# A change to a kernel

A Trainium2 kernel in raw Bass. Each change is traced through the code before it is run; then its result is given, and at the end why.

## The inputs

From the reference program:

~~~python
D_MODEL = 1024
BATCH = 1
SEQ = 512
DEPTH = 1
CHUNK = 64
Q_BLOCK = 128
HEAD_DIM = 64
H_FOX = 8
H_CHK = 8
W_FOX = H_FOX * HEAD_DIM
W_CHK = H_CHK * HEAD_DIM
LEFT_CHUNKS = 8
MAX_REL = 128
N_REL = 2 * MAX_REL + 1
N_BRANCH = 2
D_FF = 4 * D_MODEL
EPS = 1e-6
NEG = -1e30
N_IN = 3 * W_FOX + H_FOX + 3 * W_CHK + N_BRANCH * D_MODEL
SPLITS = tuple(np.cumsum([W_FOX, W_FOX, W_FOX, H_FOX, W_CHK, W_CHK, W_CHK]).tolist())
DEPTH_2 = 2
N_EVEN = (DEPTH_2 + 1) // 2
N_ODD = DEPTH_2 // 2
DN_ALPHA = (2.0 * DEPTH_2) ** 0.25
DN_BETA = (8.0 * DEPTH_2) ** -0.25
LN_EPS = 1e-5
RMS_EPS = 1e-6
GLA_HEADS = 4
GLA_DK = 64
GLA_DV = 128
GLA_GATE_RANK = 16
GLA_TAU = 16.0
GLA_QK = GLA_HEADS * GLA_DK
GLA_V = GLA_HEADS * GLA_DV
GLA_SPLITS = (GLA_QK, GLA_QK, GLA_V, GLA_V, GLA_GATE_RANK)
GLA_IN = sum(GLA_SPLITS)
GLA_OFFSETS = tuple(int(o) for o in np.cumsum(GLA_SPLITS)[:-1])
RW_HEADS = 8
RW_N = 64
RW_W = RW_HEADS * RW_N
RW_DECAY_RANK = 64
RW_A_RANK = 64
RW_GATE_RANK = 160
def setup_inputs(seed=0):
    out = dict(first_inputs(seed))
    for name, value in second_inputs(seed + 1).items():
        if name != "x":
            out[name + "_2"] = value
    return out
def setup_inputs(seed=0):
    import zlib
    import numpy as np
    out = dict(_drawn_inputs(seed))
    spreads = {}
    factors = {'norm1': 7.732,
     'norm2': 3.188,
     'gla_gate_b_2': 7.721,
     'gla_norm_g_2': 8.0,
     'rwkv_w2_2': 2.979,
     'rwkv_a0_2': 8.0,
     'rwkv_k_k_2': 8.0,
     'rwkv_k_a_2': 8.0,
     'rwkv_r_k_2': 3.261,
     'rwkv_ln_g_2': 8.0,
     'rwkv_ln_b_2': 8.0,
     'mla_q_norm_g_2': 8.0,
     'mla_w_q_b_2': 3.131,
     'mla_kv_norm_g_2': 8.0}
    for name, (base, spread) in spreads.items():
        noise = np.random.default_rng([zlib.crc32(name.encode()), seed]).standard_normal(out[name].shape)
        drawn = base * np.exp(spread * noise) if base else spread * noise
        out[name] = __import__('jax').numpy.asarray(drawn.astype(out[name].dtype))
    for name, factor in factors.items():
        out[name] = (out[name] * factor).astype(out[name].dtype)
    return out
~~~

## The kernel

This version passes the check below. Parts that the changes do not touch are left out, as marked.

~~~python
import math
from contextlib import ExitStack
import numpy as np
import concourse.bass as bass
from concourse import mybir
F32 = mybir.dt.float32
F32R = mybir.dt.float32r
BF16 = mybir.dt.bfloat16
I32 = mybir.dt.int32
ACT = mybir.ActivationFunctionType
ALU = mybir.AluOpType
AX = mybir.AxisListType
P = 128
T = 512
D = 1024
KD = D // P
NT = T // P
HD = 64
# ... lines 19 to 28 left out
class Signal:
    def __init__(self, sem):
        self.sem, self.base = sem, 0
    def at(self, n):
        return self.sem, n + self.base
class Chain:
    def __init__(self, eng, signal, before=0):
        self.eng, self.counter, self.before, self.n = eng, signal, before, 0
    def link(self, instruction):
        self.n += 1
        instruction.then_inc(self.counter.sem, 1)
        self.eng.wait_ge(*self.counter.at(self.n + self.before))
class Core:
    def __init__(self, nc, ctx):
        self.nc, self.ctx, self.counters, self.stage_no, self.named = nc, ctx, {}, 0, 0
    def sb(self, ctx, name, shape, dtype=F32, side="left"):
        return ctx.enter_context(self.nc.sbuf_tensor(f"{name}_{self.stage_no}", shape, dtype, side=side))
# ... lines 46 to 60 left out
def spread(ap, count, axis=1):
    shape = list(ap.shape)
    shape.insert(axis, count)
    return ap.unsqueeze(axis).broadcast_to(shape)
# ... lines 65 to 68 left out
def constants(core, A):
    nc, ctx = core.nc, core.ctx
    core.x = core.sb(ctx, "x", [P, KD, T])
    core.ident = core.sb(ctx, "ident", [P, P])
    core.ones = core.sb(ctx, "ones", [P, 32])
    core.mean_ones = core.sb(ctx, "mean_ones", [P, P])
    core.head_ones = core.sb(ctx, "head_ones", [P, P])
# ... lines 76 to 86 stand in the diff
               ("k_a", A["rwkv_k_a_2"][0]), ("r_k", A["rwkv_r_k_2"][0].rearrange("h n -> (h n)")),
               ("rln_g", A["rwkv_ln_g_2"][0]), ("rln_b", A["rwkv_ln_b_2"][0]),
               ("mu", A["rwkv_mu_2"][0][0:14 * P]), ("mu_tail", A["rwkv_mu_2"][0][RW_IN - P:RW_IN]),
               ("q_g", A["mla_q_norm_g_2"][0]), ("kv_g", A["mla_kv_norm_g_2"][0])]
    for layer in range(2):
        for half in range(2):
# ... lines 93 to 95 left out
    for name, src in vectors:
# ... lines 97 to 101 left out
    core.places, core.row_tiles = places, -(-at // P)
    core.vec = core.sb(ctx, "vec", [P, core.row_tiles * P])
    core.v = {name: core.vec[:, at:at + n] for name, _, at, n in places}
def make_masks(core, e, chain):
# ... lines 106 to 115 left out
    chain.link(e.affine_select(out=core.causal_mask[:, T - P:T], in_=core.causal_mask[:, T - P:T],
                               compare_op=ALU.is_ge, fill=MASKED, base=0,
                               pattern=[[-1, P]], channel_multiplier=1))
# ... lines 119 to 123 left out
    chain.link(e.affine_select(out=core.in_chunk[:, :, :], in_=core.in_chunk[:, :, :],
                               compare_op=ALU.is_ge, fill=0.0, base=0,
                               pattern=[[-C32, CPT], [0, HD]], channel_multiplier=1))
    chain.link(e.affine_select(out=core.in_chunk[:, :, :], in_=core.in_chunk[:, :, :],
                               compare_op=ALU.is_ge, fill=0.0, base=C32 - 1,
                               pattern=[[C32, CPT], [0, HD]], channel_multiplier=-1))
    chain.link(e.memset(core.pick_pair_head[:, :, :], 0.0))
# ... lines 131 to 143 stand in the diff
class Span:
    def __init__(self, signal, n):
        self.sem, self.before = signal.sem, signal.base
        signal.base += n
# ... lines 148 to 169 left out
        S, (_, (_, a22)) = self.pair.seven.S, self.pair.blocks()
# ... lines 171 to 178 left out
class Weights:
# ... lines 180 to 193 left out
        load.before, self.users[room] = self.users.get(room), load
        self.loads.append(load)
        return load
    def add(self, kt, tiles, pieces, width=P):
        load = self.add_load(kt, pieces, width, self.singles % self.LOADS)
        self.singles += 1
        part = Part(self, len(self.parts), kt * tiles * width, load)
        load.freed = [self.lo.at(part.g + 1)]
        self.parts.append(part)
        return part
# ... lines 204 to 223 left out
    def load(self, e, n):
# ... lines 225 to 228 left out
        if load.chunks == 2:
# ... lines 230 to 232 left out
            for half, dst in enumerate(load.pair.seven.extra):
                e.dma_start(dst.rearrange("p (k n) -> p k n", n=P), src[:, kt // 2 * half:kt // 2 * (half + 1), :])                 .then_inc(self.landed[load.room].sem, 16)
            return
        for k0, kt, at, width, src in load.pieces:
            t, col = divmod(at, load.width)
            first = t * load.kt * load.width
            dst = self.raw_of(load)[:, first:first + load.kt * load.width].rearrange("p (k n) -> p k n", n=load.width)
            dst = dst[:, k0:k0 + kt, col:col + width]
            if src.shape[-1] < width:
                dst = dst.rearrange("p k (h n) -> p (k h) n", n=src.shape[-1])
            e.dma_start(dst, src).then_inc(self.landed[load.room].sem, 16)
# ... lines 244 to 259 left out
        last = u % self.group == self.group - 1 or u == self.tiles - 1
# ... lines 261 to 297 left out
    def __init__(self, job, u, cols, group=1):
        self.job, self.u, self.cols, self.group = job, u, cols, group
# ... lines 300 to 302 left out
class Gemm:
    BANKS, FEW = 6, 2
    def __init__(self, core, ctx, jobs, norms=(), first_parts=9, slots=5, few_banks=None, bank=None, given=0, few_first=None,
                 pair=None, ahead=None, home=None):
        self.core, self.ctx, self.weights, self.jobs, self.early = core, ctx, core.weights, jobs, first_parts
# ... lines 308 to 336 left out
        self.bank = bank or [core.ps(ctx, f"acc{r}", [P, T]) for r in range(self.BANKS)]
        few, before = False, {}
# ... lines 339 to 421 left out
        for at, src in part.sources():
# ... lines 423 to 428 left out
        for at, src in part.sources():
# ... lines 430 to 557 left out
class SevenProducts(Hook):
    def __init__(self, core, g, jobs, norm, high_at, low_at, sums_at, made_at, extra, extra_free, splits, free=None,
                 high_free=None):
        self.core, self.g, self.w, self.norm, self.splits, self.free = core, g, core.weights, norm, splits, free
# ... lines 562 to 567 left out
        self.S = core.alias(name("s"), [P, 4 * T], F32, sums_at)
# ... lines 569 to 582 left out
        core, half, w = self.core, T // 2, self.w
# ... lines 584 to 603 left out
        before = None
# ... lines 605 to 627 left out
        w, g, i, half = self.w, self.g, s.pair.i, T // 2
# ... lines 629 to 631 left out
        step = 0
# ... lines 633 to 672 left out
    def scalar_pair(self, e, s):
# ... lines 674 to 677 left out
        e.activation(self.kept[:, :], self.halves(s.banks[0])[0], ACT.Copy).then_inc(w.kept.sem, 1)
        for old in s.carried + s.pair.parts[0:1 if s.last else 2]:
            for part in g.next_of(old):
                g.split_high(e, part)
    def scalar_after(self, e, n):
        for k, after in enumerate(self.splits):
            if n == after:
# ... lines 685 to 687 left out
                e.activation(self.hi[:, k, :, :], self.t[:, k, :, :], ACT.Copy).then_inc(self.t_hi.sem, 1)
    def vector_pair(self, e, s):
# ... lines 690 to 693 left out
        for old in s.carried[:1]:
# ... lines 695 to 702 left out
        e.tensor_tensor(z[:, 0:3:2, :], p2_p6, spread(self.kept[:, :], 2), ALU.add).then_inc(w.added.sem, 1)
        for old in s.carried[1:]:
# ... lines 705 to 708 left out
        e.tensor_tensor(z[:, 3:5, :], p5_p7, spread(z[:, 2, :], 2), ALU.add).then_inc(w.added.sem, 1)
# ... lines 710 to 713 left out
        for old in (a,) if s.last else (a, b):
# ... lines 715 to 722 left out
        for k, after in enumerate(self.splits):
# ... lines 724 to 733 left out
class Keep(Epilogue):
    DVE_TAKES = (0, 0)
    def __init__(self, dst, func=None, scale=1.0):
        self.dst, self.func, self.scale = dst, func or ACT.Copy, scale
# ... lines 738 to 741 left out
    def scalar(self, e, g, s):
        e.wait_ge(*g.finished(s))
        e.activation(self.dst(s.u)[:, s.cols], s.acc, self.func, scale=self.scale).then_inc(g.act.sem, 1)
# ... lines 745 to 754 left out
    def __init__(self, dst, share, shift, first=0):
        self.dst, self.share, self.shift, self.shifted = dst, share, shift, shift.shifted
# ... lines 757 to 784 left out
    def __init__(self, core, alpha=1.0, x_ready=always):
# ... lines 786 to 877 left out
    def __init__(self, core, src, high, low, after=(-1,) * KD):
        self.src, self.high, self.low, self.after = src, high, low, after
# ... lines 880 to 882 left out
        for k, after in enumerate(self.after):
# ... lines 884 to 886 left out
        for k, after in enumerate(self.after):
# ... lines 888 to 897 left out
        self.tile, self.func, self.after = tile, func, after
        self.done = Span(core.sig("through"), len(after))
    def scalar_after(self, e, n):
        for k, after in enumerate(self.after):
# ... lines 902 to 907 left out
        self.k, self.cols, self.h, self.after, self.before = k, cols, h, after, before
class Norm(Hook):
    RING, LATE_SQUARES = T * 4, False
    def __init__(self, core, src, n, squares, high=None, low=None, in_place=True, g=None, b=None, eps=0.0, features=D,
                 spans=HALVES, level=(-1, -1), root=(0, 0), scale=(-1, -1), ready=None, readers=(), lane=0, free=None, free_bank=None):
        self.core, self.src, self.n, self.high, self.low, self.in_place = core, src, n, high, low, in_place
# ... lines 914 to 924 left out
        self.rooted, self.spread = Span(core.sig("norm_rooted"), H), Span(core.sig("norm_spread"), H)
# ... lines 926 to 948 left out
        bank, at = (self.core.stat_bank[h], T // 2) if self.H == 2 else (self.core.stat_bank[1], 0)
# ... lines 950 to 993 left out
    def level(self, e, h):
        e.wait_ge(*self.summed.at(self.last_of[h] + 1))
        sums, level, at = self.sums_of(h), self.stat_of(h, 0), h * self.quarter
        if self.early:
            e.tensor_scalar(level, self.early_sums()[:, at:at + self.quarter], self.eps * self.features, None,
                            ALU.add).then_inc(self.added.sem, 1)
            e.wait_ge(*self.added.at(h + 1))
            e.tensor_tensor(level, level, sums, ALU.add).then_inc(self.levelled.sem, 1)
        else:
            e.tensor_scalar(level, sums, 1.0 / self.features, self.eps, ALU.mult, ALU.add).then_inc(self.levelled.sem, 1)
        e.wait_ge(*self.levelled.at(h + 1))
        e.reciprocal(self.stat_of(h, 1), self.stat_of(h, 0)).then_inc(self.inverted.sem, 1)
    def scale(self, e, h, k):
        n = h * self.n + k
        x, root = self.src(k)[:, self.spans[h]], self.root_of(h)
# ... lines 1009 to 1062 left out
    def __init__(self, core, mean=(0, 0), centre=(-1, -1), **kinds):
# ... lines 1064 to 1130 left out
def norm_space(core, ctx, layer_norms=True, at=None, bank=None):
# ... lines 1132 to 1137 left out
    core.norm_squares = buffer("norm_squares", [P, Norm.RING])
    core.norm_stat = buffer("norm_stat", [P, 2, 3, P])
    if layer_norms:
        core.norm_total = buffer("norm_total", [P, T])
    else:
        core.norm_y = buffer("norm_y", [P, 4, T // 2])
    core.stat_bank = bank or [core.ps(ctx, f"norm_bank{n}", [P, T]) for n in range(2)]
# ... lines 1145 to 1163 left out
def ln_between(core, g, name, before, layer, half):
# ... lines 1165 to 1168 left out
    return LayerNorm(core, squares=squares, mean=(a + 1.5, head + 0.5), centre=(a, b), level=(a + 1, b),
                     root=(a + 4.25, head + 3.25), scale=([(b - 1, 0, 4), (b, 4, KD)], b), **kinds)
WINDOW = 2 * P
class Start(Hook):
    EARLY, LATE = (0, 1), (2, 3)
    def __init__(self, core, ctx, A, x_tok_at, scratch_at, bank):
        self.core, self.source, self.bank = core, A["x"][0].rearrange("(t p) d -> t p d", p=P), bank
        self.x_tok = core.alias("x_tok", [P, NT, D], F32, x_tok_at)
        self.rows = core.alias("rows", [P, core.row_tiles, P], F32, scratch_at)
# ... lines 1178 to 1180 left out
        self.sums, self.root, self.eps = core.sb(ctx, "start_sums", [P, NT]), core.sb(ctx, "start_root", [P, NT]), core.sb(ctx, "start_eps", [P, 1])
        self.inverse, self.inverted = core.sb(ctx, "start_inverse", [P, NT]), Span(core.sig("start_inverted"), NT)
# ... lines 1183 to 1199 left out
        core, weights = self.core, self.core.weights
# ... lines 1201 to 1206 left out
        for _, src, at, n in core.places:
            e.dma_start(self.rows[at % P:at % P + n, at // P, :], src.rearrange("(k p) -> k p", p=P))\
             .then_inc(self.loaded_rows.sem, 16)
    def gpsimd_first(self, e):
        core, g = self.core, self.gemm
        chain = Chain(e, self.masks)
        e.memset(self.eps[:, :], 1e-6).then_inc(self.eps_there.sem, 1)
        chain.link(e.memset(core.ident[:, :], 0.0))
        chain.link(e.affine_select(out=core.ident[:, :], in_=core.ident[:, :], compare_op=ALU.not_equal,
                                   fill=1.0, base=0, pattern=[[-1, P]], channel_multiplier=1))
        core.n_ident = chain.n
# ... lines 1218 to 1220 left out
        core.n_masks = chain.n
# ... lines 1222 to 1252 left out
        for half in range(2):
# ... lines 1254 to 1282 left out
    def keep(self, e, t):
        e.wait_ge(*self.turned_x.at(t + 1))
        for half in range(2):
            e.tensor_copy(self.core.x[:, 4 * half:4 * half + 4, t * P:(t + 1) * P],
                          self.raw_banks(t)[half][:, :].rearrange("p (k f) -> p k f", f=P)).then_inc(self.kept_x.sem, 1)
# ... lines 1288 to 1322 left out
class PairAttention(Hook):
    SCALE = 1
    def __init__(self, core, bank, places, queries, keys, values, out, added, ready, before=None, apart=False, turn=2,
                 split=None):
# ... lines 1327 to 1422 left out
    def scale(self, e, n):
        keys, inverse = self.unit(n)[2], self.inverse[:, n % 4:n % 4 + 1]
        e.wait_ge(*self.exped.at(n + 1))
        e.reciprocal(inverse, self.sums[:, n % 4:n % 4 + 1]).then_inc(self.inverted.sem, 1)
# ... lines 1427 to 1471 left out
class MixSplit:
# ... lines 1473 to 1476 left out
    def scalar_step(self, e, m):
        for k, step in enumerate(self.steps):
            if m == step:
# ... lines 1480 to 1482 left out
                e.activation(self.high(k), self.src(k), ACT.Copy).then_inc(self.hi.sem, 1)
# ... lines 1484 to 1488 left out
    def high_of_bank(self, e, r, bank):
        e.activation(self.high(r), bank[:, :], ACT.Copy).then_inc(self.hi.sem, 1)
# ... lines 1491 to 1545 left out
class Relative(Hook):
# ... lines 1547 to 1557 left out
    def gpsimd(self, e):
# ... lines 1559 to 1573 left out
        e.tensor_tensor(near[:, :, WINDOW - P:WINDOW], near[:, :, WINDOW - P:WINDOW],
                        spread(self.core.chunk_mask[:, :], H), ALU.add).then_inc(self.made.sem, 1)
class Rope(Hook):
# ... lines 1577 to 1589 left out
    def add(self, x, swapped, there, behind, places, scale=1.0):
        n = len(self.tiles)
        counts = [Span(self.core.sig("rope_swapped"), 32), Span(self.core.sig("rope_turned"), 3 if behind is not None else 3 * NT),
                  Span(self.core.sig("rope_placed"), 16 * len(places))]
        self.tiles.append((x, swapped, there, behind, places, scale, counts))
        return n
# ... lines 1596 to 1606 left out
    def place(self, e, n):
        x, _, _, behind, places, _, (_, turned, placed) = self.tiles[n]
        e.wait_ge(*turned.at(3 if behind is not None else 3 * NT))
        for rows, dst in places:
            e.dma_start(dst, x[rows, :]).then_inc(placed.sem, 16)
# ... lines 1612 to 1630 left out
    def gpsimd(self, e):
# ... lines 1632 to 1634 left out
        for rows, dst in places:
            e.dma_start(dst, x[rows, :]).then_inc(placed.sem, 16)
# ... lines 1637 to 1708 left out
    def mark(self, instruction, name):
        assert self.names[self.marked] == name, (self.names[self.marked], name)
        self.marked += 1
        instruction.then_inc(self.counter.sem, 1)
# ... lines 1713 to 1720 left out
    def mark(self, instruction, name):
        self.marked += 1
        assert self.index[name] == self.marked, (name, self.marked)
        instruction.then_inc(self.sem, 1)
    def of(self, name):
        return self.at(self.index[name])
GLA_HEADS, GLA_RANK, GLA_EXP = 4, 16, 40.0
class Gla(Hook):
# ... lines 1729 to 1766 left out
    def now(self, a, b, place):
# ... lines 1768 to 1805 left out
    def turn_keys(self, e, p):
        e.wait_ge(*self.dve.of(f"kx{p}"))
# ... lines 1808 to 1822 left out
    def updates(self, e, t):
        e.wait_ge(*self.values_there)
        for p in range(2):
            e.wait_ge(*self.pool.of(f"kx{p}{t}"))
# ... lines 1827 to 1887 left out
    def decay_sums(self, e, p):
# ... lines 1889 to 1893 left out
        e.wait_ge(*dve.of(f"scan{p}"))
# ... lines 1895 to 1931 left out
    def normalize(self, e, t):
        dve, heads = self.dve, lambda ap: ap.rearrange("p (h f) -> p h f", h=GLA_HEADS)
        total, var, inverse, root = (self.stat[:, t, n, :] for n in range(4))
# ... lines 1935 to 1947 left out
        e.wait_ge(*self.act.of(f"root{t}"))
        dve.mark(e.tensor_tensor(heads(self.y[:, :]), heads(self.y[:, :]), spread(root, P, 2), ALU.mult), f"normed{t}")
    def keep(self, e, t):
        e.wait_ge(*self.pe.of(f"Y{t}"))
        for half in range(2):
            self.dve.mark(e.tensor_scalar(self.o[:, 2 * half:2 * half + 2, t * P:(t + 1) * P],
                                          self.bank[half][:, 2 * P:4 * P].rearrange("p (h n) -> p h n", h=2),
                                          self.core.v["gla_g"][:, 0:1], None, ALU.mult), f"out{'ab'[half]}{t}")
# ... lines 1956 to 1990 left out
    def roots(self, e, t):
# ... lines 1992 to 1998 left out
        e.wait_ge(*self.dve.of(f"inverse{t}"))
        act.mark(e.activation(self.stat[:, t, 3, :], self.stat[:, t, 2, :], ACT.Sqrt), f"root{t}")
class LowRank(Hook):
# ... lines 2002 to 2011 left out
    def gpsimd(self, e):
        w2, a2, g2 = self.sources
        e.wait_ge(*self.free)
        for dst, src in ((self.wa[0:HD, :], w2), (self.wa[HD:P, :], a2), (self.g2[:, :], g2[0:P]),
                         (self.g2_tail[:, :], g2[P:P + 32])):
            e.dma_start(dst, src).then_inc(self.loaded.sem, 16)
RW_DECAY, RW_GN_EPS = 0.6065306597126334, 64e-5
def rwkv_chunks_stage(core, rw, decay, rate, gate, o, o_at, G, F, at):
    nc = core.nc
    J, PAIRS4 = range(2), 4
    both = lambda *names: [f"{s}{j}" for j in J for s in names]
    each = lambda s: [f"{s}{ch}" for ch in range(CPT)]
    def in_order(*pieces, first=(), second=()):
        steps = [[f"{name}.{n + ahead}" for ahead, names in pieces if 0 <= n + ahead < PAIRS4 for name in names]
# ... lines 2026 to 2044 stand in the diff
    pool_names = in_order((2, ["cx", "kh"]), (0, ["shifted", "gated", "gate", "q_decayed", "G_decayed"]),
                          first=["cx.0", "kh.0"])
    fills = [name for name in pe_names if name.split(".")[0] not in ("NORM", "ROOT", "BONUS")]
    number = {name: n for n, name in enumerate(fills)}
    BANKS = 7
    with ExitStack() as c:
        norm = core.sb(c, "rw_norm", [P, 3, P])
        Ms = [[core.sb(c, f"rw_M{j}{s}", [P, NT, HD]) for s in range(2)] for j in J]
# ... lines 2053 to 2057 left out
        cw, cx, En, Ew, t_sq = (here(f"rw_{s}", [P, T]) for s in ("cw", "cx", "En", "Ew", "sq"))
        kk, k2 = (core.sb(c, f"rw_{s}", [P, T])[:, :] for s in ("kk", "k2"))
        low = core.sb(c, "rw_low", [P, 3, T])
        wa, g2, g2_tail, loaded = core.low_rank.wa, core.low_rank.g2, core.low_rank.g2_tail, core.low_rank.loaded
        bh, kh = ([here(f"rw_{s}{n}", [P, T]) for n in range(2)] for s in ("bh", "kh"))
# ... lines 2063 to 2068 left out
        TXs = [[[core.sb(c, f"rw_TX{n}{j}{s}", [P, NT, 2, HD]) for s in range(2)] for j in J] for n in range(2)]
# ... lines 2070 to 2073 left out
        pe, pool = Named(core.sig("rw_pe"), pe_names), Named(core.sig("rw_pool"), pool_names)
        block = c.enter_context(nc.Block())
        def bank_of(name):
            return bank[number[name] % BANKS]
        def tiles4(name):
            return bank_of(name)[:, :].rearrange("p (t f) -> p t f", t=NT)
        def own(name, n=0, width=1):
# ... lines 2081 to 2094 stand in the diff
        @block.gpsimd
        def _(e):
            def decays(p):
                e.wait_ge(*dve.of(f"scan.{p}"))
                pool.mark(e.tensor_tensor(cx[:, :], cw[:, :], decay[:, p, :], ALU.subtract), f"cx.{p}")
            def keys(p):
                e.wait_ge(*dve.of(f"kx.{p}"))
                e.wait_ge(*act.of(f"En.{p}"))
                if p >= 2:
                    e.wait_ge(*pe.of(f"TV.{p - 2}"))
                pool.mark(e.tensor_tensor(kh[p % 2][:, :], k2, En[:, :], ALU.mult), f"kh.{p}")
            def decayed(p):
                e.wait_ge(*dve.of(f"Q.{p}"))
# ... lines 2108 to 2116 left out
            def gates(p):
                out = o[:, o_at + p, :]
                e.wait_ge(*dve.of(f"BONUS.{p}"))
                pool.mark(e.tensor_scalar(out, out, core.v["rln_b"][:, p:p + 1], None, ALU.add), f"shifted.{p}")
                e.wait_ge(*pool.of(f"shifted.{p}"))
                e.wait_ge(*act.of(f"LG.{p}"))
# ... lines 2123 to 2134 left out
            over_steps(step)
        @block.tensor
        def _(e):
# ... lines 2138 to 2144 stand in the diff
                    e.wait_ge(*need)
                pe.mark(emit(bank_of(name)), name)
            def fill_both(s, p, tiles, out, lhsT, rhs):
# ... lines 2148 to 2155 left out
            def over_halves(lhsT, rhs, width):
                def emit(b):
                    for t in range(NT):
                        for half in range(2):
                            rows = slice(HD * half, HD * half + HD)
                            last = e.matmul(b[rows, t * width:(t + 1) * width], lhsT[rows, t, :], rhs[rows, t],
                                            start=True, stop=True)
                    return last
                return emit
# ... lines 2165 to 2182 left out
            def norm_sums(p):
                if p:
                    e.wait_ge(*dve.of(f"BONUS.{p - 1}"))
                e.wait_ge(*act.of(f"sq.{p}"))
# ... lines 2187 to 2190 left out
            def norm_roots(p):
                e.wait_ge(*act.of(f"root.{p}"))
# ... lines 2193 to 2203 left out
            def gates(p):
# ... lines 2205 to 2208 left out
                fill(f"LG.{p}", emit, act.of("sig14"))
            def chunk_products(p):
                e.wait_ge(*dve.of(f"bh.{p}"))
                for j in J:
# ... lines 2213 to 2244 stand in the diff
                if s == "BA":
                    fill_both("BA", p, range(NT), lambda b, t: b[:, t * P:(t + 1) * P], lambda rows, c: lhsT[rows, c],
                              lambda rows, c: cols[rows, 1, c])
# ... lines 2248 to 2263 left out
            def values(p):
                e.wait_ge(*act.of(f"TV.{p}"))
# ... lines 2266 to 2344 left out
            norm_sums(0)
            norm_roots(0)
            over_steps(step)
# ... lines 2348 to 2354 stand in the diff
                e.wait_ge(*act.of(f"LA.{p}"))
                if p:
                    e.wait_ge(*pool.of(f"kh.{p - 1}"))
                dve.mark(ts(k2, rate[:, p, :], -1.0, core.v["k_a"][:, p:p + 1], ALU.add, ALU.mult), f"t.{p}")
            def key_products(p):
                e.wait_ge(*dve.of(f"t.{p}"))
                dve.mark(stt(out=k2, in0=k2, scalar=1.0, in1=rw[:, 4 + p, :], op0=ALU.add, op1=ALU.mult), f"kx.{p}")
# ... lines 2362 to 2364 left out
            def last_decays(p):
                e.wait_ge(*act.of(f"Ew.{p}"))
                dve.mark(e.tensor_copy(last_w[:, p, :], Ew[:, C32 - 1:T:C32]), f"last.{p}")
            def key_norm(p):
                e.wait_ge(*pe.of(f"NORM.{p}"))
                dve.mark(ts(norm[:, 0, :], ready_bank[:, 0:P], 1e-24, None, ALU.max), f"NORM.{p}")
                e.wait_ge(*dve.of(f"NORM.{p}"))
                dve.mark(e.reciprocal(norm[:, 1, :], norm[:, 0, :]), f"inverse.{p}")
            def keys(p):
                e.wait_ge(*pe.of(f"ROOT.{p}"))
                dve.mark(tt(kk, kk, ready_bank[:, :], ALU.mult), f"kk.{p}")
                e.wait_ge(*act.of(f"Ex.{p}"))
                e.wait_ge(*dve.of(f"kk.{p}"))
# ... lines 2378 to 2381 left out
                e.wait_ge(*act.of(f"En.{p}"))
                e.wait_ge(*dve.of(f"bb.{p}"))
                dve.mark(tt(bh[p % 2][:, :], kk, En[:, :], ALU.mult), f"bh.{p}")
            def queries(p):
                dve.mark(stt(out=t_sq[:, :], in0=rw[:, p, :], scalar=core.v["r_k"][:, p:p + 1], in1=k2, op0=ALU.mult,
                             op1=ALU.mult), f"rk.{p}")
                dve.mark(tt(ar[p % 2][:, 1, :], rw[:, p, :], Ew[:, :], ALU.mult), f"rh.{p}")
            def bonus(p):
                e.wait_ge(*pe.of(f"BONUS.{p}"))
                dve.mark(tt(o[:, o_at + p, :], ready_bank[:, :], rw[:, 8 + p, :], ALU.mult), f"BONUS.{p}")
            def matrices(p):
# ... lines 2393 to 2422 stand in the diff
                    dve.mark(tt(ba[j][:, :, :], tiles4(f"BA{j}.{p}"), spread(core.tri[:, 1, :], NT), ALU.mult), f"BA{j}.{p}")
            def key_masks(p, half):
                for j in J:
                    name = f"KA{'ab'[half]}{j}.{p}"
                    e.wait_ge(*pe.of(name))
                    dve.mark(tt(ka[j][:, 2 * half:2 * half + 2, :, :].rearrange("p t a f -> p t (a f)"),
                                bank_of(name)[:, :].rearrange("p (t f) -> p t f", t=2),
                                spread(core.tri[:, 0:2, :].rearrange("p a f -> p (a f)"), 2), ALU.mult), name)
            def keep_queries(p):
                e.wait_ge(*pe.of(f"Q.{p}"))
# ... lines 2433 to 2440 left out
            def step(pair):
# ... lines 2442 to 2455 left out
                if chain is not None:
                    level(chain, 2)
# ... lines 2458 to 2460 left out
                if chain is not None:
                    level(chain, 4)
                if ahead is not None:
# ... lines 2464 to 2470 stand in the diff
                    keys(ahead)
# ... lines 2472 to 2478 stand in the diff
            keys_alone(0)
            key_norm(0)
            decays(0)
# ... lines 2482 to 2488 left out
        def _(e):
            def keep(name, dst, src):
                e.wait_ge(*pe.of(name))
# ... lines 2492 to 2499 stand in the diff
                    act.mark(e.activation(dst[:, p, :], bank_of(f"{s}.{p}")[:, :], ACT.Sigmoid, bias=core.v[bias][:, p:p + 1]),
                             f"{s}.{p}")
            def squares(p):
                if p:
                    e.wait_ge(*pe.of(f"BONUS.{p - 1}"))
                e.wait_ge(*dve.of(f"kk0.{p}"))
                act.mark(e.activation(t_sq[:, :], kk, ACT.Square), f"sq.{p}")
            def exponentials(p):
# ... lines 2508 to 2510 left out
                e.wait_ge(*dve.of(f"scan.{p}"))
# ... lines 2512 to 2515 left out
            def root(p):
                e.wait_ge(*dve.of(f"inverse.{p}"))
                act.mark(e.activation(norm[:, 2, :], norm[:, 1, :], ACT.Sqrt), f"root.{p}")
            def begin(p):
                e.wait_ge(*pe.of(f"TA.{p}"))
# ... lines 2521 to 2536 left out
            def step(pair):
# ... lines 2538 to 2546 left out
                if chain is not None:
                    powers(chain, 4, 0)
                if tail is not None:
                    values(tail)
                if ahead is not None:
                    exponentials(ahead)
                if chain is not None:
                    powers(chain, 8, 1)
# ... lines 2555 to 2562 stand in the diff
                    finish(tail)
                else:
                    act.mark(e.activation(low[:, 1, :], rw[:, 13, :], ACT.Sigmoid), "sig13")
                    act.mark(e.activation(low[0:32, 2, :], rw[96:P, 14, :], ACT.Sigmoid), "sig14")
# ... lines 2567 to 2575 left out
class States(Hook):
    ROOM = 3
    CENTRE, VAR, ROOT = (0.75, 1.75, 2.75, 3.75), (1.25, 2.25, 3.25, 4.25), (3.5, 4.0, 4.75, 5.5)
    def __init__(self, core, o, y, q, G, S, gate, squares, stat, early, bank):
# ... lines 2580 to 2586 left out
        level = lambda t: [f"var{t}", f"inverse{t}"]
# ... lines 2588 to 2639 left out
    def tensor(self, e, a, b):
# ... lines 2641 to 2648 left out
        for t in range(NT):
            if a <= self.VAR[t] < b:
                e.wait_ge(*self.act.of(f"sq{t}"))
# ... lines 2652 to 2657 left out
        for t in range(NT):
            if a <= self.ROOT[t] < b:
                e.wait_ge(*self.act.of(f"root{t}"))
# ... lines 2661 to 2675 left out
    def level(self, e, t):
        e.wait_ge(*self.pe.of(f"var{t}"))
        self.dve.mark(e.tensor_scalar(self.stat_of(0, t), self.stat_bank[:, 0:P], 1.0 / HD, RW_GN_EPS, ALU.mult, ALU.add),
                      f"var{t}")
        e.wait_ge(*self.dve.of(f"var{t}"))
        self.dve.mark(e.reciprocal(self.stat_of(1, t), self.stat_of(0, t)), f"inverse{t}")
    def finish(self, e, t):
        y, out = self.tile(self.y, t), self.o[:, 4:8, t * P:(t + 1) * P]
        e.wait_ge(*self.pe.of(f"root{t}"))
# ... lines 2685 to 2760 left out
    def root(self, e, t):
        e.wait_ge(*self.dve.of(f"inverse{t}"))
# ... lines 2763 to 2822 left out
    def add(name, tiles, kt, pieces, group=1):
        jobs[name] = Job(w, name, tiles, kt, pieces, group)
# ... lines 2825 to 2946 left out
def mix_and_ffn(core, ctx, A, o, o_at, wide, wide_at):
# ... lines 2948 to 2969 left out
    J["branch"].bind(lambda s, k: (hid_hi[:, 4 * (s.u % 2) + k, :], hid_lo[:, 4 * (s.u % 2) + k, :]), branch_ready,
                     GatedSum(wide, y, tile_of(core.AH), tile_of(core.AL), sigmoids.wait))
# ... lines 2972 to 3038 left out
def even_out_to_end(core, ctx, A, o, o_at, out):
# ... lines 3040 to 3051 left out
    wide = core.wide
# ... lines 3053 to 3097 left out
    kv_norm = Norm(core, tile_of(o, 6), 2, [Square(k, WHOLE, 0, head + 4 + k, head + 7) for k in range(2)],
                   tile_of(kv_hi), tile_of(kv_lo), g=core.v["kv_g"], eps=1e-6, features=MLA_KV, spans=(WHOLE,),
                   level=(head + 6,), root=(head + 9,), scale=(head + 8,), readers=(v0,),
                   ready=lambda k, h: J["kv"].epilogue.there(g, g.sub_of(J["kv"], k, 1)))
    there = [g.last_sub(J["q"], k).n for k in range(6)]
    q_norm = Norm(core, tile_of(o), 6, [Square(k, WHOLE, 0, there[k], there[k] + 1.5) for k in range(6)],
                  tile_of(core.AH), tile_of(core.AL), g=core.v["q_g"], eps=1e-6, features=MLA_Q, spans=(WHOLE,),
                  level=(v0 - 1,), root=(v0 + 3,), scale=(v0 + 2,), readers=(g.start_of(J["qr0"]),), lane=1,
# ... lines 3106 to 3157 left out
def places_over(span, n, behind):
    total, found = sum(t for _, t in span) - behind, []
    for i in range(n):
        left = behind + (i + 0.5) / n * total
# ... lines 3162 to 3178 left out
class TokenEnd(Hook):
# ... lines 3180 to 3233 left out
    def finish(self, e, t):
        mean, var = self.moments[:, t, 0:1], self.moments[:, t, 1:2]
        level, inverse, root = (s[:, t:t + 1] for s in (self.level, self.inverse, self.root))
# ... lines 3237 to 3259 left out
def first_block(core, A, scratch, o, o_at):
    with ExitStack() as c:
        activations(core, c)
        wide, wide_at = core.sb(core.free_wide, "wide", [P, 2 * KD, T], side="right"), core.nc.sbuf_top
# ... lines 3264 to 3309 left out
~~~

## The check

Each version is built for the chip and then run in the instruction-level simulator with its race detector on. The run must end, and the outputs must be finite and agree with the reference within bounds. A version can fail by a data race, a semaphore race, a deadlock, NaN or inf, wrong values, a read of memory that it has not written, or a refusal by the build. The simulator fills memory that was never written with NaN and refuses most reads of bytes that still belong to an earlier tile.

## Change 1, to the kernel above

~~~diff
--- before.py
+++ after.py
@@ -76,11 +76,11 @@
     core.centre = core.sb(ctx, "centre", [P, P])
     core.head_ident = core.sb(ctx, "head_ident", [P, HD])
     core.chunk_mask = core.sb(ctx, "chunk_mask", [P, P], BF16)
-    core.tri = core.sb(ctx, "tri", [P, 3, P])
+    core.tri = core.sb(ctx, "tri", [P, 2, P])
     core.in_chunk = core.sb(ctx, "in_chunk", [P, CPT, HD])
     core.scan_keep = core.sb(ctx, "scan_keep", [P, T])
     core.pick_pair_head = core.sb(ctx, "pick_pair_head", [P, 4, P])
-    core.of_own_half = core.sb(ctx, "of_own_half", [P, 2, HD])
+    core.of_own_half = core.sb(ctx, "of_own_half", [P, HD])
     vectors = [("norm2", A["norm2"][0]), ("final", A["final_norm"]),
                ("gla_b", A["gla_gate_b_2"][0]), ("gla_g", A["gla_norm_g_2"][0]),
                ("w0", A["rwkv_w0_2"][0]), ("a0", A["rwkv_a0_2"][0]), ("k_k", A["rwkv_k_k_2"][0]),
@@ -131,13 +131,12 @@
     pick = core.pick_pair_head[:, :, :].rearrange("p n (j f) -> p n j f", j=2)
     chain.link(e.affine_select(out=pick, in_=pick, compare_op=ALU.not_equal, fill=1.0, base=0,
                                pattern=[[-32, 4], [-16, 2], [0, HD]], channel_multiplier=1))
-    for n, (base, step) in enumerate([(-1, 1), (0, 1), (-1, -1)]):
+    for n, (base, step) in enumerate([(-1, 1), (0, 1)]):
         tri = core.tri[:, n, :].rearrange("p (c f) -> p c f", f=C32)
         chain.link(e.tensor_copy(tri, core.in_chunk[:, :, 0:C32]))
         chain.link(e.affine_select(out=core.tri[:, n, :], in_=core.tri[:, n, :], compare_op=ALU.is_ge,
                                    fill=0.0, base=base, pattern=[[step, P]], channel_multiplier=-step))
-    for n, src in enumerate((core.tri[:, 0, :], core.tri[:, 2, :])):
-        chain.link(e.tensor_tensor(core.of_own_half[:, n, :], src[:, 0:HD], src[:, HD:P], ALU.add))
+    chain.link(e.tensor_tensor(core.of_own_half[:, :], core.tri[:, 0, 0:HD], core.tri[:, 0, HD:P], ALU.add))
 def activations(core, ctx):
     core.AH = core.sb(ctx, "act_hi", [P, KD, T], F32R)
     core.AL = core.sb(ctx, "act_lo", [P, KD, T], F32R)
@@ -2026,19 +2025,19 @@
                  for n in range(-1, PAIRS4)]
         return list(first) + steps[0] + list(second) + sum(steps[1:], [])
     low_of = lambda *pairs: [f"{s}.{p}" for p in pairs for s in ("LW", "LA")]
-    pe_names = in_order((1, ["MT0", "MT1", "BONUS"]), (0, ["TA", "TB"] + both("BA") + both("KAa")), (1, both("M2", "T2")),
-                        (0, both("KAb") + ["TK", "TV"]), (1, both("M4", "TX4")), (2, ["NORM"]), (0, both("AV")),
-                        (1, both("M8", "TX8")), (0, ["LG"] + both("P")), (1, both("M16", "X8")), (0, ["Q"]), (2, ["ROOT"]),
+    pe_names = in_order((1, ["MT0", "MT1", "BONUS"]), (0, ["TA", "TB"] + both("BA") + both("KAa")), (1, both("T2")),
+                        (0, both("KAb") + ["TK", "TV"]), (1, both("TX4")), (2, ["NORM"]), (0, both("AV")),
+                        (1, both("TX8")), (0, ["LG"] + both("P")), (1, both("TX16")), (0, ["Q"]), (2, ["ROOT"]),
                         (0, each("G")), (1, both("X16")), (0, each("F")), (0, ["Y"]),
                         first=low_of(0, 1) + ["NORM.0", "ROOT.0"], second=low_of(2, 3))
-    dve_names = in_order((1, both("M", "T") + both("X1") + ["BONUS"]), (0, both("BA") + both("KAa")), (1, both("T2")), (0, both("KAb")),
-                         (2, ["kk0", "t"]), (1, both("T4", "X2")), (2, ["kx", "scan"]), (1, both("T8", "X4")),
-                         (2, ["last", "NORM", "inverse"]), (1, both("X8")), (0, ["Q"]), (2, ["kk", "ah", "bb", "bh"]),
+    dve_names = in_order((1, both("T") + both("M") + both("X1") + ["BONUS"]), (0, both("BA") + both("KAa")), (1, both("M2")), (0, both("KAb")),
+                         (2, ["kk0", "t"]), (1, both("M4", "X2")), (2, ["kx", "scan"]), (1, both("M8", "X4")),
+                         (2, ["last", "NORM", "inverse"]), (1, both("M16", "X8")), (0, ["Q"]), (2, ["kk", "ah", "bb", "bh"]),
                          (0, each("G")), (1, both("X16")), (2, ["rk", "rh"]),
                          first=["low_a"] + [f"{s}.0" for s in ("kk0", "NORM", "inverse", "scan", "t", "kx", "last", "kk", "ah",
                                                                "bb", "bh", "rk", "rh")])
-    act_names = in_order((0, ["TA", "TB"]), (1, both("M2")), (0, ["TK", "TV"]), (2, ["sq"]), (1, both("M4")), (0, both("AV")),
-                         (2, ["Ew", "En", "Ex"]), (1, both("M8")), (0, ["LG"] + both("P")), (1, both("M16")), (2, ["root"]),
+    act_names = in_order((0, ["TA", "TB"]), (1, both("T2")), (0, ["TK", "TV"]), (2, ["sq"]), (1, both("T4")), (0, both("AV")),
+                         (2, ["Ew", "En", "Ex"]), (1, both("T8")), (0, ["LG"] + both("P")), (2, ["root"]),
                          (0, each("F") + ["Y"]),
                          first=["tanh", "sq.0"] + low_of(0, 1) + [f"{s}.0" for s in ("root", "Ew", "En", "Ex")],
                          second=["sig13", "sig14"] + low_of(2, 3))
@@ -2081,14 +2080,17 @@
             return bank_of(name)[:, n * 2 * P:(n + width) * 2 * P].rearrange("p (t w f) -> p t w f", t=NT, f=HD)
         def of_chunks(parts, p, ch):
             return parts[ch // 2][:, p, ch % 2 * NT * HD:(ch % 2 + 1) * NT * HD]
-        def taker(name):
+        def takers(name):
             s, p = name.split(".")
             if s[:2] == "MT":
-                return dve.of(f"T{s[2:]}.{p}")
+                return [dve.of(f"T{s[2:]}.{p}")]
+            if s[:2] == "T2":
+                return [act.of(name), dve.of(f"M{s[1:]}.{p}")]
             if s[:2] == "TX":
-                return dve.of(f"X{int(s[2]) // 2}{s[3:]}.{p}")
-            by_act = s[0] in "LMFPY" or s[:2] in ("TA", "TB", "TK", "TV", "AV")
-            return (act if by_act else dve).of(name)
+                power, j = int(s[2:-1]), s[-1]
+                return [dve.of(f"X{power // 2}{j}.{p}")] + ([act.of(f"T{power}{j}.{p}")] if power < 16 else [])
+            by_act = s[0] in "LFPY" or s[:2] in ("TA", "TB", "TK", "TV", "AV")
+            return [(act if by_act else dve).of(name)]
         def over_steps(step):
             for n in range(-1, PAIRS4):
                 step(lambda ahead: n + ahead if 0 <= n + ahead < PAIRS4 else None)
@@ -2138,7 +2140,8 @@
             def free(name):
                 n = number[name]
                 if n >= BANKS:
-                    e.wait_ge(*taker(fills[n - BANKS]))
+                    for taken in takers(fills[n - BANKS]):
+                        e.wait_ge(*taken)
             def fill(name, emit, *needs):
                 free(name)
                 for need in needs:
@@ -2213,32 +2216,25 @@
                     free(f"MT{j}.{p}")
                 a, b = ar[p % 2][:, 0, :], bh[p % 2]
                 for t in range(NT):
-                    for n, (left, right) in enumerate(((a, b), (b, a))):
-                        for half in range(2):
-                            cols = slice(t * P + HD * half, t * P + HD * half + HD)
-                            for j in J:
-                                rows, out = slice(HD * j, HD * j + HD), bank_of(f"MT{j}.{p}")[HD * half:HD * half + HD, :]
-                                last = e.matmul(out[:, n * 2 * P + t * HD:n * 2 * P + (t + 1) * HD], left[rows, cols],
-                                                right[rows, cols], start=True, stop=True)
-                                if t == NT - 1 and n == 1 and half == 1:
-                                    pe.mark(last, f"MT{j}.{p}")
+                    for half in range(2):
+                        cols = slice(t * P + HD * half, t * P + HD * half + HD)
+                        for j in J:
+                            rows, out = slice(HD * j, HD * j + HD), bank_of(f"MT{j}.{p}")[HD * half:HD * half + HD, :]
+                            last = e.matmul(out[:, t * HD:(t + 1) * HD], b[rows, cols], a[rows, cols], start=True, stop=True)
+                            if t == NT - 1 and half == 1:
+                                pe.mark(last, f"MT{j}.{p}")
             def level(p, power):
                 for j in J:
                     now, TX = Ms[j][power.bit_length() % 2 ^ 1], TXs[p % 2][j]
                     if power == 1:
-                        fill(f"M2{j}.{p}", over_halves(TX[0][:, :, 0, :], now, HD), dve.of(f"T{j}.{p}"))
-                        fill(f"T2{j}.{p}", over_halves(now, TX[0][:, :, 0, :], HD))
+                        fill(f"T2{j}.{p}", over_halves(now, TX[0][:, :, 0, :], HD), dve.of(f"M{j}.{p}"))
                         continue
                     both = TX[power.bit_length() % 2 ^ 1]
-                    fill(f"M{2 * power}{j}.{p}", over_halves(both[:, :, 0, :], now, HD), dve.of(f"T{power}{j}.{p}"),
-                         act.of(f"M{power}{j}.{p}"))
-                    if power < 8:
-                        fill(f"TX{2 * power}{j}.{p}", over_halves(now, both, 2 * HD), dve.of(f"X{power // 2}{j}.{p}"))
-                    else:
-                        fill(f"X8{j}.{p}", over_halves(now, both[:, :, 1, :], HD), dve.of(f"X4{j}.{p}"))
+                    fill(f"TX{2 * power}{j}.{p}", over_halves(now, both, 2 * HD), act.of(f"T{power}{j}.{p}"),
+                         dve.of(f"M{power}{j}.{p}"), dve.of(f"X{power // 2}{j}.{p}"))
             def last_level(p):
                 for j in J:
-                    fill(f"X16{j}.{p}", over_halves(Ms[j][0], TXs[p % 2][j][0][:, :, 1, :], HD), act.of(f"M16{j}.{p}"),
+                    fill(f"X16{j}.{p}", over_halves(Ms[j][0], TXs[p % 2][j][0][:, :, 1, :], HD), dve.of(f"M16{j}.{p}"),
                          dve.of(f"X8{j}.{p}"))
             def score_both(s, p, lhsT):
                 cols = ar[p % 2]
@@ -2348,7 +2344,7 @@
         @block.vector
         def _(e):
             tt, ts, stt = e.tensor_tensor, e.tensor_scalar, e.scalar_tensor_tensor
-            mask_T, mask_M, ident = core.of_own_half[:, 0, :], core.of_own_half[:, 1, :], core.head_ident[:, :]
+            mask_T, ident = core.of_own_half[:, :], core.head_ident[:, :]
             def keys_alone(p):
                 dve.mark(ts(kk, rw[:, 4 + p, :], core.v["k_k"][:, p:p + 1], None, ALU.mult), f"kk0.{p}")
             def key_rates(p):
@@ -2393,30 +2389,31 @@
                 for j in J:
                     TX = TXs[p % 2][j]
                     e.wait_ge(*pe.of(f"MT{j}.{p}"))
-                    dve.mark(tt(Ms[j][0][:, :, :], own(f"MT{j}.{p}")[:, :, 0, :], spread(mask_M, NT), ALU.mult), f"M{j}.{p}")
-                    dve.mark(tt(TX[0][:, :, 0, :], own(f"MT{j}.{p}", 1)[:, :, 0, :], spread(mask_T, NT), ALU.mult), f"T{j}.{p}")
+                    dve.mark(tt(TX[0][:, :, 0, :], own(f"MT{j}.{p}")[:, :, 0, :], spread(mask_T, NT), ALU.mult), f"T{j}.{p}")
+                for j in J:
+                    e.wait_ge(*dve.of(f"T{j}.{p}"))
+                    dve.mark(e.transpose(Ms[j][0][:, :, :], TXs[p % 2][j][0][:, :, 0, :]), f"M{j}.{p}")
                 for j in J:
                     TX = TXs[p % 2][j]
-                    e.wait_ge(*dve.of(f"T{j}.{p}"))
                     dve.mark(tt(TX[1][:, :, 1, :], TX[0][:, :, 0, :], spread(ident, NT), ALU.add), f"X1{j}.{p}")
             def squares(p):
                 for j in J:
                     e.wait_ge(*pe.of(f"T2{j}.{p}"))
-                    dve.mark(e.tensor_copy(TXs[p % 2][j][1][:, :, 0, :], own(f"T2{j}.{p}")[:, :, 0, :]), f"T2{j}.{p}")
+                    dve.mark(e.transpose(Ms[j][1][:, :, :], own(f"T2{j}.{p}")[:, :, 0, :]), f"M2{j}.{p}")
             def level(p, power):
                 for j in J:
                     name, old, new = f"TX{2 * power}{j}.{p}", TXs[p % 2][j][power // 2 % 2], TXs[p % 2][j][power // 2 % 2 ^ 1]
                     e.wait_ge(*pe.of(name))
-                    dve.mark(e.tensor_copy(new[:, :, 0, :], own(name, 0, 2)[:, :, 0, :]), f"T{2 * power}{j}.{p}")
+                    dve.mark(e.transpose(Ms[j][power.bit_length() % 2][:, :, :], own(name, 0, 2)[:, :, 0, :]), f"M{2 * power}{j}.{p}")
                     add(p, j, power, old, new, own(name, 0, 2)[:, :, 1, :])
             def add(p, j, power, old, new, part):
                 e.wait_ge(*dve.of(f"X{power // 2}{j}.{p}"))
                 dve.mark(tt(new[:, :, 1, :], old[:, :, 1, :], part, ALU.add), f"X{power}{j}.{p}")
-            def last_levels(p, power):
+            def last_level(p):
                 for j in J:
-                    name, TX = f"X{power}{j}.{p}", TXs[p % 2][j]
+                    name, TX = f"X16{j}.{p}", TXs[p % 2][j]
                     e.wait_ge(*pe.of(name))
-                    add(p, j, power, TX[power // 8 % 2], TX[power // 8 % 2 ^ 1], own(name)[:, :, 0, :])
+                    add(p, j, 16, TX[0], TX[1], own(name)[:, :, 0, :])
             def score_masks(p):
                 for j in J:
                     e.wait_ge(*pe.of(f"BA{j}.{p}"))
@@ -2464,7 +2461,7 @@
                     last_decays(ahead)
                     key_norm(ahead)
                 if chain is not None:
-                    last_levels(chain, 8)
+                    level(chain, 8)
                 if tail is not None:
                     keep_queries(tail)
                 if ahead is not None:
@@ -2472,7 +2469,7 @@
                 if tail is not None:
                     keep_transitions(tail)
                 if chain is not None:
-                    last_levels(chain, 16)
+                    last_level(chain)
                 if ahead is not None:
                     queries(ahead)
             dve.mark(e.tensor_copy(low[HD:P, 0, :], rw[HD:P, 12, :]), "low_a")
@@ -2492,8 +2489,9 @@
                 act.mark(e.activation(dst, src, ACT.Copy), name)
             def powers(p, power, dst):
                 for j in J:
-                    name = f"M{power}{j}.{p}"
-                    keep(name, Ms[j][dst][:, :, :], own(name)[:, :, 0, :])
+                    fill, wide = (f"T2{j}.{p}", 1) if power == 2 else (f"TX{power}{j}.{p}", 2)
+                    e.wait_ge(*pe.of(fill))
+                    act.mark(e.activation(TXs[p % 2][j][dst][:, :, 0, :], own(fill, 0, wide)[:, :, 0, :], ACT.Copy), f"T{power}{j}.{p}")
             def rates(p):
                 for s, dst, bias in (("LW", decay, "w0"), ("LA", rate, "a0")):
                     e.wait_ge(*pe.of(f"{s}.{p}"))
@@ -2555,8 +2553,6 @@
                 if tail is not None:
                     keep(f"LG.{tail}", gate[:, tail, :], bank_of(f"LG.{tail}")[:, :])
                     solutions(tail)
-                if chain is not None:
-                    powers(chain, 16, 0)
                 if ahead is not None:
                     root(ahead)
                 if tail is not None:
~~~

### Trace

1. Hunks in order.
- `tri` shrinks to 2 planes and `of_own_half` to one `[P, HD]` plane.
- The mask loop drops the third triangle, and one add builds the half mask.
- `pe_names`: M2..M16 fills go, and X8 becomes TX16.
- `dve_names`: T, M (transposed), X1, then M2, M4/X2, M8/X4, M16/X8.
- `act_names`: T2, T4, T8 replace M2..M16.
- `taker` becomes `takers`, a list; `free` waits on each entry.
- The MT fill keeps only the (b, a) product, in columns 0 to 255.
- PE `level` has new operands and waits, and `last_level` a new wait.
- DVE `matrices`, `squares` and `level` use `e.transpose`.
- The DVE step calls `level(chain, 8)` and `last_level(chain)`.
- ACT `powers` writes TXs, and the call for 16 is gone.

2. Do the masks keep their meaning? The old `of_own_half[:, 0]` came from `tri[:, 0]`, and the new add reads `core.tri[:, 0, 0:HD]` and `HD:P`, so it is the same mask. `key_masks` reads `core.tri[:, 0:2, :]` and `BA` reads plane 1. No printed line reads plane 2.

3. MT product. The old n=1 pass had left=b, right=a at column 256 + t*64. The new one writes `out[:, t * HD:(t + 1) * HD]` with b, a. `own(f"MT{j}.{p}")` covers columns 0:256 as t=4, w=1, f=64, so T is read where it is written. The two row tiles j=0 and j=1 still go to different banks. The mark falls at t=3, half=1, once per j.

4. Is a 32x32 block transpose enough for M? The Trainium skill states that the Vector transpose works on 32x32 blocks independently. Each mask half is 64 rows by 64 columns with 32-wide chunks, so only diagonal 32-blocks are non-zero. Transposing each in place gives M = T^T. The fill `over_halves(now, TX[0][:, :, 0, :], HD)` then gives M^T T = T², also block diagonal, so M2 from `own(f"T2{j}.{p}")` is its transpose too. One tensor input from PSUM is within the PSUM rule; the Trainium skill does not say more of a PSUM source for this transpose.

5. Name order. `both("T") + both("M") + both("X1")` gives T0 T1 M0 M1 X10 X11, and `matrices` has three loops in that order. `level(p, 2)` marks M40, X20, M41, X21, matching `both("M4","X2")`. `level(p, 8)` marks M160, X80, M161, X81, matching `both("M16", "X8")`. `last_level` marks X160, X161. ACT marks T2, T4, T8. The lists agree.

6. `takers`. For T20 the list is act T20 and dve M20. For TX40, `s[2:-1]` is "4", giving dve X20 and act T40; M40 precedes X20 on DVE. For TX160, "16" gives dve X80 and no ACT entry, since ACT never reads it. Reuse is guarded against both readers.

7. Do the two readers of one bank conflict? ACT `powers` waits `pe.of(fill)` and reads `own(fill, ...)[:, :, 0, :]`. DVE `squares` or `level` waits on the same PE mark and transposes the same columns. No wait orders one against the other. The Trainium skill's PSUM page says that two engines on one bank and quadrant collide even when both only read. Nothing printed closes this: T2, TX4 and TX8 are all exposed. Whether they overlap depends on each queue's earlier work: ACT has TA/TB before T2, DVE has the score masks. It stands as a possible conflict.

8. The M buffers. M is in Ms[0] and M2 in Ms[1]. `level(p, 2)` writes `Ms[j][power.bit_length() % 2]`, 2 % 2 = 0, M4 in Ms[0]. Power 4: 3 % 2 = 1, M8 in Ms[1]. Power 8: 4 % 2 = 0, M16 in Ms[0]. PE reads index bit_length % 2 ^ 1: 0, 1, 0, 1 for powers 1, 2, 4, 8, and `last_level` reads Ms[0]. All agree. Each overwrite follows the PE mark of the fill that read the old contents.

9. The T halves. ACT `powers(chain, 4, 0)` puts T4 in TX[0] and `powers(chain, 8, 1)` puts T8 in TX[1]. The T2 call is left out. PE reads `both` at TX[1], TX[0], TX[1] for powers 2, 4, 8. T4 overwrites T in TX[0] after PE TX4, which waited on dve M2 and X1, so DVE's reads of T are finished.

10. Where do the X halves go? DVE `level` takes old = TXs[power // 2 % 2] and new = the other.
- X1 is in TX[1].
- Power 2: 1 % 2 = 1, old TX[1] holding X1, new TX[0]. X2 is in TX[0].
- Power 4: 2 % 2 = 0, old TX[0] holding X2, new TX[1]. X4 is in TX[1].
- Power 8: 4 % 2 = 0, old TX[0], new TX[1].

At power 8 the running sum X4 is in TX[1], yet `old` is TX[0], which still holds X2. The removed call used `TX[power // 8 % 2]`, 8 // 8 % 2 = 1, old TX[1] and new TX[0]. The parity formula was valid for 2 and 4 only.

11. Follow it. PE fill TX16 reads TX[1] with X4 and gives the correct increment T⁸·X4. DVE then writes X2 + increment into TX[1], overwriting X4. Next, PE `last_level` reads `TXs[p % 2][j][0][:, :, 1, :]`, which is TX[0] and still X2, so X16's product is T¹⁶·X2. DVE `last_level` does `add(p, j, 16, TX[0], TX[1], ...)`, storing X2 + T¹⁶·X2 in TX[1]. The inverse should be the sum of T⁰..T³¹; what is stored is T⁰..T³ plus T¹⁶..T¹⁹. Twelve powers, T⁴ to T¹⁵, and T²⁰ to T³¹ are missing. This happens for each of the four pairs, both j, in any schedule.

12. Does that turn into NaN, or a read of unwritten bytes? TX[0]'s X half was written by X2 in the same pair, so all bytes are written and finite. Waits on X8 are met, since the marks are counted, so there is no hang. The effect is numerical only. T is strictly triangular over 32 tokens with products of normalised keys, so its fourth and higher powers are small but not zero. The kernel carries high and low splits elsewhere, which suggests tight bounds, and the layer norm gain there is scaled by 8.

13. Weighing. The X parity fault is certain on every schedule and gives finite wrong numbers. The ACT and DVE reads of one bank are a possible conflict, dependent on overlap and on whether two reads are counted. The forecast is a run that ends with wrong values; a PSUM bank conflict is the second candidate.

Verdict before the run: it gives wrong values (chance of passing: 4 in 100).

### Result

The version failed with a data race.

~~~text
PsumBankConflict: PSUM bank conflict (core 0): Activation READ(rw_bank6_3) and the earlier DVE READ(rw_bank6_3) both use PSUM bank 6, partitions 0-31, and nothing orders them: the earlier instruction is DVE instruction #819 and engine Activation is only synchronized with DVE instructions through #814.
Prior Instruction I-10756 : DVE StreamTranspose wait:S[rw_pe]>=10 out=[dt.float32@rw_M01_3_set:[[256, 128], [1, 256]]] in=[dt.float32@rw_bank6_3_set:[[512, 128], [1, 256]]]  update:S[rw_dve]++1
Current Instruction I-11113 : ACT Activation wait:S[rw_pe]>=10 out=[dt.float32@rw_TX001_3_set:[[512, 128], [128, 4], [1, 64]]] in=[dt.float32@rw_bank6_3_set:[[512, 128], [1, 256]], 0, 1, 0] func=ActivationFunctionType.Copy  update:S[rw_act]++1
~~~

## Trying a fix

Step 7 found it: both readers wait for `rw_pe` 10, `T20.0`; Activation knows DVE through #814, not #819, which writes `M20.0`. A repair must order ACT after every DVE read, including the X adds, for T2, TX4 and TX8. Steps 10 and 11's X parity fault needs mending too.

~~~diff
--- before.py
+++ after.py
@@ -2403,5 +2403,6 @@
             def level(p, power):
                 for j in J:
-                    name, old, new = f"TX{2 * power}{j}.{p}", TXs[p % 2][j][power // 2 % 2], TXs[p % 2][j][power // 2 % 2 ^ 1]
+                    name, TX = f"TX{2 * power}{j}.{p}", TXs[p % 2][j]
+                    old, new = TX[power.bit_length() % 2 ^ 1], TX[power.bit_length() % 2]
                     e.wait_ge(*pe.of(name))
                     dve.mark(e.transpose(Ms[j][power.bit_length() % 2][:, :, :], own(name, 0, 2)[:, :, 0, :]), f"M{2 * power}{j}.{p}")
@@ -2492,4 +2493,5 @@
                     fill, wide = (f"T2{j}.{p}", 1) if power == 2 else (f"TX{power}{j}.{p}", 2)
                     e.wait_ge(*pe.of(fill))
+                    e.wait_ge(*dve.of(f"M2{j}.{p}" if power == 2 else f"X{power // 2}{j}.{p}"))
                     act.mark(e.activation(TXs[p % 2][j][dst][:, :, 0, :], own(fill, 0, wide)[:, :, 0, :], ACT.Copy), f"T{power}{j}.{p}")
             def rates(p):
~~~

ACT now reads each shared bank after the last DVE read of it: `M2`, `X2` or `X4`. None of these needs the T half that waits for it, and the printed name orders show no cycle, though left-out waits could hold one. The bit length gives old halves 1, 0, 1 for powers 2, 4, 8, so X4 reaches X8. A hidden fault in the transpose's strided source or in a left-out reader of the removed mask planes remains possible. Chance of passing: 86 in 100.

The patched version passed the check.

The run confirms that the patched version passes; it was not run on a chip. The wait cures the conflict: ACT's copy of each T2, TX4 and TX8 fill now follows DVE's last read of that bank, so the two engines' reads of one fill no longer overlap. The try's "must order ACT after every DVE read" is too strict: the rule asks only that ACT's read and each DVE read of the bank be ordered, in either direction. ACT's kept `pe.of(fill)` wait is now implied by the new one. Both hunks ran together, so neither is proven alone, and the parity fault was never seen as wrong values.

## Why change 1 failed

The deciding rule is in the message and in the PSUM page that step 7 cites: two engines on one bank and quadrant need an order, reads included. The kernel before the change filled M2 and T2 separately, so each of those fills had one reading engine.

That page measured overlapping ScalarE and VectorE reads raising `PSUM_COLLISION` with mostly wrong data, so on a chip the error and wrong data are to be expected when the two reads overlap.

The trace in hindsight. Step 7 found the pair and cited the right rule, then left it at "It stands as a possible conflict". Step 13 ranked it second because it was "dependent on overlap and on whether two reads are counted". The page cited in step 7 counts reads against reads, and the check asks for an order, not for an observed overlap. The two printed waits, both only on the PE mark, gave no order, and the message confirms that no left-out line gave one for `T20.0`. T20.0 also comes in the first step, long before any output is compared.

Steps 10 and 11 hold on a recount: the stored sum lacks 24 powers. That wrong-value result was not seen in a run, since the race stopped the failing version first, and the patched version mends both faults at once. Step 12's "suggests tight bounds" was a guess.

To carry over. When a change lets two engines access one PSUM bank in the same quadrant, even if both only read, look for an order between the two accesses, in either direction, by a wait of one on the other or through a chain of waits. A shared wait on the matmul, or a refill guard that waits for both, does not order them, and the missing order ranks above a wrong-value fault met later.
